# A change to a kernel

A Trainium2 kernel in raw Bass. Each change is traced through the code before it is run; then its result is given, and at the end why.

## The inputs

From the reference program:

~~~python
D_MODEL = 1024
BATCH = 1
SEQ = 256
DEPTH = 1
N_META = 16
RET_HEADS = 8
RET_QK_DIM = 128
RET_V_DIM = 128
RET_CHUNK = 128
ROPE_BASE = 10000.0
LRU_WIDTH = D_MODEL
LRU_BLOCKS = 4
LRU_BLOCK = LRU_WIDTH // LRU_BLOCKS
CONV_WIDTH = 4
LRU_C = 8.0
FFN_HIDDEN = ((8 * D_MODEL // 3 + 255) // 256) * 256
RET_QK = RET_HEADS * RET_QK_DIM
RET_V = RET_HEADS * RET_V_DIM
IN_COLS = 2 * RET_QK + 2 * RET_V + 2 * LRU_WIDTH + 2 * D_MODEL
NORM_EPS = 1e-6
CHUNK = 64
D_MIX = D_MODEL
D_MLSTM = D_MIX // 2
N_MLSTM_HEADS = 4
DH_MLSTM = D_MLSTM // N_MLSTM_HEADS
CONV_W = 4
D_GMLP = D_MIX - D_MLSTM
N_GMLP_GROUPS = 8
DG_GMLP = D_GMLP // N_GMLP_GROUPS
GMLP_BLOCK = 128
D_IN = 4 * D_MLSTM + 2 * N_MLSTM_HEADS + 2 * D_GMLP
N_EXPERT_GROUPS = 4
EXPERTS_PER_GROUP = 8
N_EXPERTS = N_EXPERT_GROUPS * EXPERTS_PER_GROUP
TOP_K = 2
D_FF_EXPERT = 512
MOE_BLOCK = 128
EPS = 1e-6
_drawn_inputs = setup_inputs
def setup_inputs(seed=0):
    out = dict(first_inputs(seed))
    for name, value in second_inputs(seed + 1).items():
        if name != "x":
            out[name + "_2"] = value
    return out
def setup_inputs(seed=0):
    import zlib
    import numpy as np
    out = dict(_drawn_inputs(seed))
    spreads = {}
    factors = {'lru_ba': 64.0,
     'lru_bx': 44.841,
     'b_igate_2': 64.0,
     'g_mlstm_out_2': 12.014,
     'g_gmlp_v_2': 49.28,
     'b_spatial_2': 64.0,
     'g_gmlp_out_2': 11.611,
     'b_router_group_2': 48.812,
     'b_router_expert_2': 24.703,
     'final_g_2': 8.382,
     'ffn_norm_w': 2.741,
     'norm2_g_2': 7.123}
    for name, (base, spread) in spreads.items():
        noise = np.random.default_rng([zlib.crc32(name.encode()), seed]).standard_normal(out[name].shape)
        drawn = base * np.exp(spread * noise) if base else spread * noise
        out[name] = __import__('jax').numpy.asarray(drawn.astype(out[name].dtype))
    for name, factor in factors.items():
        out[name] = (out[name] * factor).astype(out[name].dtype)
    return out
~~~

## The kernel

This version passes the check below. Parts that the changes do not touch are left out, as marked.

~~~python
from contextlib import ExitStack
import numpy as np
import concourse.bass as bass
from concourse import mybir
F32 = mybir.dt.float32
F32R = mybir.dt.float32r
ALU = mybir.AluOpType
ACT = mybir.ActivationFunctionType
AX = mybir.AxisListType
P = 128
D = 1024
KT = D // P
T = 256
NM = 16
# ... lines 15 to 22 left out
CAP = 64
NFIX = 4
PAIRS = (20, 16)
# ... lines 26 to 32 left out
def tables():
    f = np.float32
    inv = (f(10000.0) ** (-np.arange(0, 128, 2, dtype=f) / f(128))).astype(f)
    ang = (np.arange(TT, dtype=f)[:, None] * inv[None, :]).astype(f)
    cos, sin = np.cos(ang).astype(f), np.sin(ang).astype(f)
    rot = np.zeros((P, 2, TT), f)
    rot[:, 0] = np.concatenate([cos, cos], axis=1).T
    rot[:64, 1], rot[64:, 1] = sin.T, -sin.T
    logg = np.log(1.0 - 2.0 ** (-5.0 - np.arange(H1, dtype=np.float64)))
    d = np.arange(TT)[None, :] - np.arange(P)[:, None]
    dec = np.where(d[:, None, :] >= 0, np.exp(np.maximum(d, 0)[:, None, :] * logg[None, :, None]) * 128 ** -0.5, 0.0)
    tri = (np.arange(T)[None, :] >= np.arange(P)[:, None]).astype(f)
    neg = np.where(tri > 0, 0.0, -1.0e30).astype(f)
    sel = np.zeros((P, 4, P), f)
    for h in range(4):
        sel[h, h, :] = 1.0
    desc = np.zeros((P, 64), f)
    desc[:, 0:32] = np.arange(32, 0, -1)
    desc[:, 32:36] = np.arange(4, 0, -1)
    desc[:, 36] = -0.5
    desc[:, 37:64] = -0.5
    pl = np.zeros((P, 1024), f)
    pl[:, 0:128] = np.arange(P)[None, :] > np.arange(P)[:, None]
    pl[:, 128:256] = 1.0
    own = (np.arange(NE) < NFIX).astype(f)
    pl[:, 256:288] = own
    pl[:, 288:320] = own * CAP * np.arange(NE)
    pl[:, 320:352] = CAP * NFIX - CAP * own
    pl[:, 352:384] = 1.0
    pl[:, 384:896] = np.arange(512)
# ... lines 63 to 69 stand in the diff
    }
class Tally:
    def __init__(self, sem):
        self.sem, self.n = sem, 0
    def up(self):
        self.n += 1
        return 1
SPAN = [(0, NM), (NM, P), (NM + P, P)]
NW = 3
N_YN, N_CH, N_POS = 11, 20, 30
PROJ = [("lru0", (0, 1, 2, 3), (0, 1, 2, 3), "DDDD"), ("lru1", (0, 1, 2, 3), (4, 0, 1, 2), "DDDD"),
# ... lines 81 to 87 left out
        ("bl0", (1, 2), (0, 1), "DD"), ("bl1", (1, 2), (3, 4), "DD"),
        ("br0", (1, 2), (0, 1), "DD"), ("br1", (1, 2), (3, 4), "DD"),
        ("wo0", (1, 2), (0, 1), "DD"), ("wo1", (1, 2), (3, 4), "DD")]
PAIRED = {"wo0", "o20"}
COLUMNS = {"lru0", "lru1", "q0", "q1", "k0", "k1", "lg0", "lg1"}
for _j in range(7):
    if _j < 6:
        PROJ.append((f"g{_j}", (1, 2), (0, 1), "AA"))
    if _j == 5:
        PROJ.append((f"up{_j}", (1, 2), (2, 3), "DD"))
    if _j:
        PROJ.append((f"dn{_j - 1}", (1, 2), (), "--"))
    if _j < 5:
        PROJ.append((f"up{_j}", (1, 2), (2, 3), "DD"))
PROJ += [("qk0", (1, 2), (0, 1), "AD"), ("qk1", (1, 2), (3, 4), "AD"),
         ("ug", (1, 2), (0, 1), "AA"), ("vg", (1, 2), (3, 4), "AA"),
         ("vm", (1, 2), (0, 1), "AA"), ("so", (1, 2), (3, 4), "AA"),
         ("o20", (1, 2), (0, 1), "DD"), ("o21", (1, 2), (3, 4), "DD")]
# ... lines 106 to 127 left out
def build(nc, io, out):
    with ExitStack() as ctx:
        def sb(name, shape, dt=F32):
            return ctx.enter_context(nc.sbuf_tensor(name, shape, dt))
        def sem(name):
            return ctx.enter_context(nc.semaphore(name))
# ... lines 134 to 145 left out
        psum = [ctx.enter_context(nc.psum_tensor(f"pb{i}", [P, 512], F32)) for i in range(8)]
        with ExitStack() as cut:
            def sbr(name, shape):
                return cut.enter_context(nc.sbuf_tensor(name, shape, F32R))
# ... lines 150 to 152 left out
            st = cut.enter_context(nc.sbuf_tensor("st", [P, 4, 512], F32))
# ... lines 154 to 159 left out
        c1 = sb("c1", [P, 16])
        eid = sb("eid", [1, 40], mybir.dt.int32)
        live = sb("live", [1, 40], mybir.dt.int32)
        flag = sb("flag", [P, 1], mybir.dt.int32)
# ... lines 164 to 168 left out
        X = reg(0, 2048, 2)
# ... lines 170 to 203 left out
        XH = flat(al)[:, 0:2048].rearrange("p (a k q) -> p a k q", a=2, k=KT)
        XL = flat(bh).rearrange("p (a k q) -> p a k q", a=2, k=KT)
        XN = reg(5, 2048, 2).rearrange("p a (k q) -> p a k q", k=KT)
        X8 = X.rearrange("p a (q k) -> p a k q", k=KT)
        U, ONE, OWN, OWN64, START, ONE32, IOTA, ABOVE = (tab[:, a:b] for a, b in (
# ... lines 209 to 214 left out
        def prods(i):
            return st[:, i - 1, :]
        col, cuts, PAGE = {}, [], []
        for page, names in enumerate((ROWS0, ROWS1, ROWS2)):
            PAGE.append(sum(n for _, _, _, n in cuts))
            at = 0
            for name, n in names:
                col[name] = PAGE[page] + at
                cuts.append((name, page, at, n))
                at += n
        assert PAGE == [0, 8, P]
        n_page2 = at
# ... lines 227 to 235 left out
        s_desc, s_x, s_par, s_lru, s_c, s_dec = (sem(n) for n in ("d_desc", "d_x", "d_par", "d_lru", "d_c", "d_dec"))
        s_spa, s_c2, s_c3, s_out, s_fg = (sem(n) for n in ("d_spa", "d_c2", "d_c3", "d_out", "d_final_g"))
        s_ring = [sem(f"d_ring{i}") for i in range(NS + 5)]
        s_xc, s_first, s_mix = [sem("d_x_left"), sem("d_x_right")], [sem(f"d_first{i}") for i in range(4)], sem("d_mix")
        s_rots = sem("rot_scaled")
        s_part, s_parT, s_lpad, s_spl, s_spa_ = (sem(n) for n in ("par_turned", "par_columns", "lru_pad", "splus", "splus_act"))
        s_sq, s_nv, s_np, s_xs, s_nt, s_nh, s_nl = (sem(n) for n in (
            "squares", "mean", "rstd", "x_scaled", "x_turned", "x_hi", "x_lo"))
        s_hi, s_lo, s_mm = sem("w_hi"), sem("w_lo"), sem("w_products")
        s_ea, s_ev = sem("out_by_act"), sem("out_by_dve")
        s_conv, s_gm, s_gate = (sem(n) for n in ("conv", "gate_products", "gates"))
        s_rbc, s_rbt, s_rb = (sem(n) for n in ("scales_wide", "scales_turned", "scales_rows"))
        s_sa, s_sc, s_sqr = sem("scan_act"), sem("scan_dve"), sem("scan_sqrt")
        s_qk = sem("qkT")
        s_hs, s_hd, s_ho, s_hc = (sem(n) for n in ("head_scores", "head_decayed", "head_out", "head_copied"))
        s_zg, s_zm, s_zh, s_zl = (sem(n) for n in ("z_gelu", "z_product", "z_hi", "z_lo"))
        s_on, s_op, s_og = sem("o_mean"), sem("o_rstd"), sem("o_gated")
        s_gt, s_gh, s_gl = sem("go_turned"), sem("go_hi"), sem("go_lo")
        s_m, s_mt, s_mh, s_ml = sem("mixed"), sem("mixed_turned"), sem("mixed_hi"), sem("mixed_lo")
        s_ft, s_fh, s_fl, s_h2 = (sem(n) for n in ("hidden_turned", "hidden_hi", "hidden_lo", "residual"))
        s_f1, s_f1a, s_f1p = sem("final_dve"), sem("final_squares"), sem("final_rstd")
        s_dn, s_xh, s_xl = sem("down_half"), sem("x_normed_hi"), sem("x_normed_lo")
        s_w8h, s_w8l, s_gif, s_gia = sem("if_hi"), sem("if_lo"), sem("if_products"), sem("if_copied")
        s_qt, s_qc, s_cq, s_cs = sem("qk_turned"), sem("qk_copied"), sem("qk_conv"), sem("qk_silu")
        s_ra, s_rd, s_rc, s_rr = sem("rows_act"), sem("rows_dve"), sem("rows_turned"), sem("rows_columns")
        s_wt, s_ws = sem("ws_turned"), sem("ws_masked")
        s_ms, s_md, s_me, s_mo, s_my = (sem(n) for n in ("m_scores", "m_weights", "m_exp", "m_out", "m_scaled"))
        s_vs, s_vn, s_vp, s_sp, s_gy = (sem(n) for n in ("vg_squares", "vg_dve", "vg_rstd", "spatial", "gated"))
        s_y, s_yp, s_yt, s_yh, s_yl = (sem(n) for n in ("y_dve", "y_rstd", "y_turned", "y_hi", "y_lo"))
        s_one = sem("ones")
        s_lg, s_rt_d, s_rt_a, s_rk = sem("logits"), sem("route_dve"), sem("route_act"), sem("ranks")
        s_sel, s_gx, s_xga, s_xgd = sem("selected"), sem("gathered"), sem("gather_act"), sem("gather_dve")
        s_ch, s_sg, s_hp, s_htp, s_ht = (sem(n) for n in ("chunk_used", "silu", "hidden", "hid_turned", "hidT"))
# ... lines 269 to 274 stand in the diff
        assert N0 == len(PROJ)
        parts = []
        for i, (_, _, kn, _, n) in enumerate(chunks):
            if NAMES[i] in COLUMNS:
                parts.append([(i, b, KT, P) for b in range(4)])
                continue
            step = 1024 // n if n < 1024 else 1
            ks = list(range(0, kn, step))
            if i >= N0 - 2:
                ks = ks[2:] + ks[:2]
            parts.append([(i, k, min(step, kn - k), n) for k in ks])
# ... lines 286 to 290 left out
        for i in range(N0):
# ... lines 292 to 295 left out
            elif i == 0 or NAMES[i - 1] not in PAIRED:
# ... lines 297 to 299 left out
        for c, (p, *_) in enumerate(pieces):
# ... lines 301 to 305 left out
            elif c == PIECES[p][-1] and banks:
# ... lines 307 to 329 left out
            return slots[m % 8]
        def slot_view(s):
            if s < NS:
                return ring[:, s, :].rearrange("p (j n) -> p j n", j=2)
            if s == NS + 2:
                return R[:, 1:5:3, 0:2048]
            if s == NS + 4:
                return R[:, 3:10:6, 0:2048]
            if s == NS + 3:
# ... lines 339 to 345 stand in the diff
            v = slot_view(chunk_slot(m))
            if m % 6 < 4:
                return v[:, kk // 4, kk % 4 * 512:kk % 4 * 512 + 512]
            return v[:, kk // 2, kk % 2 * 1024:kk % 2 * 1024 + 1024]
        def chunk_here(m, NQ):
            s = chunk_slot(m)
            dense = len([i for i in range(1, N0) if i % NS == s]) if s < NS else 0
            loads = sum(2 if halves(x // 6, NQ) else 1 for x in range(m + 1) if chunk_slot(x) == s)
            return s_ring[s], 16 * dense + 16 * loads
# ... lines 355 to 380 left out
        def sync(e):
# ... lines 382 to 390 left out
            for name, page, at, n in cuts[1::2]:
                e.dma_start(prow[page][at:at + n, :], par_rows(name)).then_inc(s_par, 16)
# ... lines 393 to 399 left out
            def fixed(m, NQ):
                if not halves(m // 6, NQ):
# ... lines 402 to 406 left out
                for j in range(2):
                    v = w[2 * p + j].rearrange("(p k) n -> p k n", k=per)[:, k0:k0 + kn, :]
                    e.dma_start(chunk_view(m)[:, j], v).then_inc(s_ring[chunk_slot(m)], 16)
            e.wait_ge(s_lo, PIECES[N0 - 3][-1] + 1)
            fixed(0, PAIRS[0])
            e.wait_ge(s_y, N_YN)
            fixed(1, PAIRS[0])
            fixed(2, PAIRS[0])
            e.wait_ge(s_lo, PIECES[N0 - 2][-1] + 1)
            fixed(3, PAIRS[0])
            e.wait_ge(s_lo, PIECES[N0 - 1][-1] + 1)
            fixed(4, PAIRS[0])
# ... lines 419 to 423 left out
            def experts(NQ, ms):
                which, used = [None, None], [None, None]
                for m in ms:
                    e.wait_ge(s_ch, m - 7)
# ... lines 428 to 437 left out
                    if halves(p, NQ):
                        for j in range(2):
                            v = w[bass.ds(which[j], 1)].rearrange("a (p k) n -> p (a k) n", k=per)[:, k0:k0 + kn, :]
                            e.dma_start(chunk_view(m)[:, j], v, cond=used[j] == 1, cond_hint=True).then_inc(
# ... lines 442 to 447 left out
            def last(NQ):
                e.wait_ge(s_ch, 6 * (NQ - 2))
                e.dma_start(fg, io["final_g_2"].rearrange("(a n) -> a n", a=1).partition_broadcast(P)[:, 0, :]).then_inc(s_fg, 16)
                for i in range(2):
                    e.wait_ge(s_ln, 7 + i)
                    e.dma_start(out[0, i * P:(i + 1) * P, :], X[:, i, :]).then_inc(s_out, 16)
                e.wait_ge(s_out, 32)
            experts(PAIRS[1], range(8, 6 * COMMON))
            e.wait_ge(s_cf, 2)
# ... lines 457 to 463 left out
        def gpsimd(e):
# ... lines 465 to 509 left out
            e.dma_start(c40, io["blocks"]).then_inc(s_c3, 16)
# ... lines 511 to 515 left out
        def tensor(e):
# ... lines 517 to 541 left out
            def columns(name, q, x):
                c, b = pieces_of(name)[q], PROJ[NAMES.index(name)][2][q]
                a, at = (0, 0) if name[0] == "k" or name[:3] == "lru" else (NM, 256 * (q % 2) if name[0] == "q" else 0)
# ... lines 545 to 558 left out
            def norm_turn():
                for k in range(KT):
# ... lines 561 to 566 left out
                    at = 0
# ... lines 568 to 698 left out
            def x_turn(name, j0, banks):
                for i in (1, 2):
                    e.wait_ge(*OUT[name, i])
                turn4(banks[0], X, j0).then_inc(s_nt, 2)
                turn4(banks[1], X, j0 + 2).then_inc(s_nt, 2)
# ... lines 704 to 774 left out
            turn4(2, X, 0).then_inc(s_nt, 2)
            turn4(6, X, 2).then_inc(s_nt, 2)
            e.wait_ge(s_h2, 4)
            turn4(5, X, 4).then_inc(s_nt, 2)
            turn4(7, X, 6).then_inc(s_nt, 2)
# ... lines 780 to 918 left out
            CH = st[:, 0, :].rearrange("p (a i n) -> p a i n", a=8, i=2)[:, 6]
            e.wait_ge(s_rt_d, N_CH)
            e.wait_ge(s_c3, 32)
            e.matmul(psum[1][:, 32:96].rearrange("p (a n) -> p a n", a=2), ONE,
                     CH[:, 0:1, :].broadcast_to([P, 2, 32]), start=True, stop=False)
            e.matmul(psum[1][:, 32:64], U, CH[:, 1, :], start=False, stop=False)
            e.matmul(psum[1][:, 64:96], ONE, CH[:, 1, :], start=False, stop=True)
            e.matmul(psum[1][:, 0:32], U, CH[:, 0, :], start=True, stop=True).then_inc(s_rk, 1)
            def experts(NQ, pairs):
                SEL, SELT, WCOL, XG, YH, YL, SW, HP, HT = expert_tiles()
                NG = NQ // 2
# ... lines 930 to 935 stand in the diff
                        if kk % 2:
                            e.wait_ge(s_xga, 2 * g + kk // 2 + 1)
                        elif g == 1 and kk == 0:
                            e.wait_ge(s_xga, 2)
                        else:
                            e.wait_ge(s_ypd, 2 * (2 * (g - 1) + kk // 2))
                    for k in (2 * kk, 2 * kk + 1):
                        for i in range(2):
                            for x in (XL, XH):
                                t = e.matmul(psum[b][:, (k % 2) * 256:(k % 2 + 1) * 256], x[:, i, k, :], SEL[:, g % 2, i, :],
                                             start=i == 0 and x is XL, stop=i == 1 and x is XH)
                    t.then_inc(s_gx, 1)
                def weights_turn(g):
                    e.wait_ge(s_sw, 4 * g + 4)
                    e.wait_ge(s_hp, 2 * g + 1)
                    for c in range(2):
                        for i in range(2):
                            t = turn(psum[1][:, (2 * c + i) * P:(2 * c + i + 1) * P], SW[:, i, c * P:(c + 1) * P], P)
                    t.then_inc(s_swp, 1)
                def products(m, b):
                    p, h = m // 6, m % 6 // 2
                    g, off = p // 2, (p % 2) * P
                    w = chunk_view(m)
                    e.wait_ge(*chunk_here(m, NQ))
                    for k in range(4):
                        kk = 4 * h + k
                        e.wait_ge((s_xga, s_xgd)[kk // 2 % 2], 2 * g + kk // 4 + 1)
                        for j in range(2):
                            t = e.matmul(psum[b][64 * j:64 * j + 64, :], XG[g % 2][:, kk, off + 64 * j:off + 64 * j + 64],
                                         w[:, j, k, :], start=kk == 0, stop=kk == 7)
                    t.then_inc(s_ch, 1)
                def whole(p, x, b):
                    g, off = p // 2, (p % 2) * P
                    for j in range(2):
                        e.wait_ge(*chunk_here(6 * p + 2 * x + j, NQ))
                    for kk in range(KT):
                        e.wait_ge((s_xga, s_xgd)[kk // 2 % 2], 2 * g + kk // 4 + 1)
                        for j in range(2):
                            t = e.matmul(psum[b][64 * j:64 * j + 64, :], XG[g % 2][:, kk, off + 64 * j:off + 64 * j + 64],
                                         chunk_row(6 * p + 2 * x + j, kk), start=kk == 0, stop=kk == 7)
                    t.then_inc(s_ch, 2)
                def whole_down(p, more):
                    e.wait_ge(s_ht, p + 1)
                    for j in range(2):
                        e.wait_ge(*chunk_here(6 * p + 4 + j, NQ))
                    for n in range(2):
                        if n and more:
                            e.wait_ge(s_xgd, 2 * (p // 2 + 1) + p % 2 + 1)
                        elif n:
                            e.wait_ge(s_ypd, 2 * p)
                        for kk in range(4):
                            for j in range(2):
                                t = e.matmul(psum[3 - n][64 * j:64 * j + 64, :], HT[:, kk, 64 * j:64 * j + 64],
                                             chunk_row(6 * p + 4 + j, kk)[:, 512 * n:512 * n + 512], start=kk == 0,
                                             stop=kk == 3)
                    t.then_inc(s_ch, 2)
# ... lines 992 to 999 left out
                    t.then_inc(s_htp, 1)
                def combine(p, i):
                    e.wait_ge(s_swt, p // 2 + 1)
                    e.wait_ge(s_ypd, 2 * p + 2)
                    for n in range(2):
                        for y in (YL, YH):
                            t = e.matmul(psum[4 + 2 * i + n][:, :], SELT[:, p % 2, i * P:(i + 1) * P],
                                         y[:, n * 512:(n + 1) * 512], start=p == 0 and y is YL, stop=False)
                    t.then_inc(s_cb, 1)
# ... lines 1009 to 1025 stand in the diff
                            for y in (YL, YH):
                                t = e.matmul(psum[4 + 2 * i + n][:, :], SELT[:, p % 2, i * P:(i + 1) * P],
                                             y[:, n * 512:(n + 1) * 512], start=False, stop=y is YH)
                        t.then_inc(s_cb, 1)
                def down(p, more):
                    e.wait_ge(s_ht, p + 1)
                    for c in range(2):
                        m = 6 * p + 4 + c
                        w = chunk_view(m)
                        e.wait_ge(*chunk_here(m, NQ))
                        for n in range(2):
                            if c == 0 and n == 1:
                                if more:
                                    e.wait_ge(s_xgd, 2 * (p // 2 + 1) + p % 2 + 1)
                                elif p:
                                    e.wait_ge(s_ypd, 2 * p)
                            for k in range(2):
                                kk = 2 * c + k
                                for j in range(2):
                                    t = e.matmul(psum[3 - n][64 * j:64 * j + 64, :], HT[:, kk, 64 * j:64 * j + 64],
                                                 w[:, j, k, 512 * n:512 * n + 512], start=kk == 0, stop=kk == 3)
                        t.then_inc(s_ch, 1)
                for p in pairs:
# ... lines 1049 to 1052 left out
                    if not halves(p, NQ):
# ... lines 1054 to 1057 left out
                    for h in range(2) if halves(p, NQ) else ():
# ... lines 1059 to 1063 left out
                            e.wait_ge(s_swt, p // 2 + 1)
                        products(6 * p + 2 * h + 1, 1)
                    if more:
                        gather(g, 2 * (p % 2))
                    if p:
                        combine(p - 1, 0)
                    hidden_turn(p)
                    if more:
                        gather(g, 2 * (p % 2) + 1)
                    if p:
# ... lines 1074 to 1087 stand in the diff
            with e.If(over == 1):
                experts(PAIRS[0], range(COMMON, PAIRS[0]))
            with e.Else():
                experts(PAIRS[1], range(COMMON, PAIRS[1]))
        def expert_tiles():
            SW, WCOL = R[:, 6, 512:1024].rearrange("p (i n) -> p i n", i=2), sml[:, 16:18]
            XG = [R[:, a, 0:2048].rearrange("p (k n) -> p k n", k=8) for a in (2, 5)]
            YH, YL = flat(bl)[:, 0:1024], flat(bl)[:, 1024:2048]
            HT = tmpb[:, 1, :].rearrange("p (k n) -> p k n", k=4)
            return sel2[:, :, :, :], selt[:, :, :], WCOL, XG, YH, YL, SW, tmpb[:, 0, :], HT
        def scalar(e):
# ... lines 1099 to 1102 left out
            def hi():
# ... lines 1104 to 1110 left out
                elif c == PIECES[i][0]:
# ... lines 1112 to 1128 left out
            for name, page, at, n in cuts[0::2]:
                e.dma_start(prow[page][at:at + n, :], par_rows(name)).then_inc(s_par, 16)
# ... lines 1131 to 1138 left out
            for i in range(3):
# ... lines 1140 to 1145 left out
                total(xm if i == 0 else X[:, i - 1, :], sml[0:m, i:i + 1], m).then_inc(s_sq, 1)
# ... lines 1147 to 1285 left out
            for i in (1, 2):
                e.wait_ge(*OUT["wo1", i])
                e.wait_ge(s_sq, 2 + i)
                total(X[:, i - 1, :], sml[:, i:i + 1]).then_inc(s_sq, 1)
# ... lines 1290 to 1325 left out
            for i in range(2):
# ... lines 1327 to 1330 left out
                total(X[:, i, :], sml[:, 108 + i:109 + i]).then_inc(s_f1a, 1)
# ... lines 1332 to 1404 left out
            for i in (1, 2):
                e.wait_ge(*OUT["o21", i])
                e.wait_ge(*((s_sq, 6) if i == 2 else (s_vs, 2)))
                total(X[:, i - 1, :], sml[:, i:i + 1]).then_inc(s_sq, 1)
            e.wait_ge(s_np, 5)
            for i in range(2):
                e.activation(XH[:, i], X8[:, i], Copy, scale=sml[:, 1 + i:2 + i]).then_inc(s_xh, 1)
                e.activation(XN[:, i], X8[:, i], Copy, scale=sml[:, 1 + i:2 + i]).then_inc(s_xh, 1)
            M = st[:, 0, :].rearrange("p (a i n) -> p a i n", a=8, i=2)
            e.wait_ge(s_rx, 1)
            e.activation(M[:, 3, :, 0:4], M[:, 3, :, 4:8], ACT.Exp).then_inc(s_rt_a, 1)
            e.wait_ge(s_rx, 2)
            e.activation(c1[:, 14:16], c1[:, 14:16], ACT.Exp).then_inc(s_rt_a, 1)
            def experts(NQ, pairs):
                SEL, SELT, WCOL, XG, YH, YL, SW, HP, HT = expert_tiles()
                NG = NQ // 2
                def gather_out(g, kk):
                    e.wait_ge(s_gx, 4 * g + kk + 1)
                    if g >= 2:
                        e.wait_ge(s_ch, 12 * g - 14)
                    for k in (2 * kk, 2 * kk + 1):
                        t = e.activation(XG[g % 2][:, k, :], psum[2][:, (k % 2) * 256:(k % 2 + 1) * 256], Copy,
                                         scale=g2rows[:, k:k + 1])
                    t.then_inc(s_xga, 1)
                for p in pairs:
# ... lines 1430 to 1434 left out
                    e.wait_ge(s_ch, 6 * p + (3 if halves(p, NQ) else 2))
# ... lines 1436 to 1443 left out
                    for n in range(2):
                        e.wait_ge(s_ch, 6 * p + 5 + n if p == NQ - 1 else 6 * p + 6)
                        e.activation(YH[:, n * 512:(n + 1) * 512], psum[3 - n][:, :], Copy,
                                     scale=WCOL[:, p % 2:p % 2 + 1]).then_inc(s_ypa, 1)
            def last():
                for i in range(2):
# ... lines 1450 to 1452 left out
                    total(X[:, i, :], sml[:, 110 + i:111 + i]).then_inc(s_la, 1)
            experts(PAIRS[1], range(COMMON))
            e.wait_ge(s_cf, 2)
# ... lines 1456 to 1462 left out
        def vector(e):
            mult, add, sub = ALU.mult, ALU.add, ALU.subtract
            state = [0]
            def lo():
# ... lines 1467 to 1472 left out
                e.tensor_tensor(cut_view(wl, c), ring_piece(c), cut_view(wh, c), sub).then_inc(s_lo, 1)
            def two(g, dst, src, b, sem_in, sem_out):
                e.wait_ge(sem_in, g + 1)
                e.tensor_tensor(dst, psum[b][:, :].rearrange("p (a b) -> p a b", a=2), src, sub).then_inc(sem_out, 1)
            def mean(v, n):
                return e.tensor_scalar(v, v, 1.0 / n, EPS, mult, add)
            def norm_lo(k):
                e.wait_ge(s_nh, k + 1)
                e.scalar_tensor_tensor(al[:, k, :], psum[3 + k % 5][:, 0:TT], pc("mix_norm_w", k), ah[:, k, :], mult,
                                       sub).then_inc(s_nl, 1)
            def x_lo(r, j0, b, scale):
                e.wait_ge(s_nh, 8 * r + j0 + 2)
                for k in (j0, j0 + 1):
                    e.scalar_tensor_tensor(al[:, k, 0:T], psum[b][:, (k - j0) * T:(k - j0 + 1) * T], pc(scale, k), ah[:, k, 0:T],
                                           mult, sub).then_inc(s_nl, 1)
# ... lines 1488 to 1523 left out
            def scales_wide():
                e.wait_ge(s_np, 3)
                for i in range(3):
                    m = SPAN[i][1]
                    e.tensor_copy(tmpb[0:m, 0, i * P:(i + 1) * P], sml[0:m, i:i + 1].broadcast_to([m, P])).then_inc(s_rbc, 1)
# ... lines 1529 to 1680 left out
            def z_lo(k):
                e.wait_ge(s_zh, k + 1)
                e.tensor_tensor(bl[:, k, :], zf[:, k, :], bh[:, k, :], sub).then_inc(s_zl, 1)
            def o_norm(i):
# ... lines 1685 to 1689 left out
                e.tensor_tensor(o3, o3, ssq[:, i, :].unsqueeze(2).broadcast_to([P, 8, P]), mult).then_inc(s_og, 1)
# ... lines 1691 to 1765 left out
            def hidden_lo(j):
                nk = (512 if j < 5 else 256) // P
                for i in (1, 2):
                    at = (slice(None), slice(4 * (j % 2), 4 * (j % 2) + nk), slice((i - 1) * P, i * P))
                    e.wait_ge(s_fh, 2 * j + i)
                    e.tensor_tensor(bl[at], psum[1 + i][:, 0:nk * P].rearrange("p (a c) -> p a c", a=nk), bh[at],
                                    sub).then_inc(s_fl, 1)
# ... lines 1773 to 1815 left out
            e.tensor_tensor(wl8[:, :, :], wif, wh8[:, :, :], sub).then_inc(s_w8l, 1)
            s1, ss = sml[:, 108:110], sml[:, 1:3]
            def scales(q):
                if q == 0:
                    e.wait_ge(s_c2, 80)
                    for i in range(2):
                        e.wait_ge(s_h2, 3 + i)
                        e.tensor_tensor(XS[:, i, :], X[:, i, :], fnw, mult).then_inc(s_f1, 1)
                    e.wait_ge(s_f1a, 2)
                    mean(s1, D).then_inc(s_f1, 1)
                if q == 2:
                    e.wait_ge(s_f1p, 1)
                    e.wait_ge(s_f1a, 4)
                    e.tensor_tensor(ss, ss, s1, mult).then_inc(s_f1, 1)
                    e.wait_ge(s_f1, 4)
                    e.tensor_tensor(ss, ss, s1, mult).then_inc(s_f1, 1)
                    e.wait_ge(s_f1, 5)
                    mean(ss, D).then_inc(s_f1, 1)
                    for i in range(2):
                        e.tensor_scalar(X[:, i, :], XS[:, i, :], s1[:, i:i + 1], None, mult).then_inc(s_f1, 1)
                if q == 3:
                    e.wait_ge(s_f1p, 2)
                    e.tensor_tensor(ss, ss, s1, mult).then_inc(s_f1, 1)
# ... lines 1839 to 1872 left out
            e.scalar_tensor_tensor(rows(1), rows(1), 0.0, rows(2), ALU.min, sub).then_inc(s_rd, 1)
# ... lines 1874 to 1876 left out
            e.tensor_tensor(rows(5), rows(0), rows(4), sub).then_inc(s_rd, 1)
# ... lines 1878 to 1885 left out
            def ws_mask(half):
                e.wait_ge(s_wt, half + 1)
                e.tensor_tensor(WS[:, 4 * half:4 * half + 4, :], psum[6 + half][:, :].rearrange("p (g t) -> p g t", g=4),
                                tri.rearrange("p (a t) -> p a t", a=1).broadcast_to([P, 4, P]), mult).then_inc(s_ws, 1)
# ... lines 1890 to 1943 left out
            def squares(half, sums, n, at):
                v = Y[:, :, 512 * half:512 * half + 512]
                e.tensor_tensor(sq, v, v, mult).then_inc(s_y, 1)
                e.wait_ge(s_y, at + 1)
                e.tensor_reduce(sums, sq.rearrange("p a (g c) -> p (a g) c", g=512 // n), AX.X, add).then_inc(s_y, 1)
                e.wait_ge(s_y, at + 2)
                mean(sums, n).then_inc(s_y, 1)
            def normed(half, sums, n):
                g_ = 512 // n
                for i in range(2):
                    v = Y[:, i, 512 * half:512 * half + 512].rearrange("p (g c) -> p g c", g=g_)
                    e.tensor_tensor(v, v, sums[:, g_ * i:g_ * i + g_].unsqueeze(2).broadcast_to([P, g_, n]),
# ... lines 1956 to 1975 left out
            def y_lo(g, j0, b):
                e.wait_ge(s_yh, g + 1)
                for j in (j0, j0 + 1):
                    s_ = pc("g_mlstm_out_2", j) if j < 4 else pc("g_gmlp_out_2", j - 4)
                    t = e.scalar_tensor_tensor(bl[:, j, :], psum[b][:, (j - j0) * 256:(j - j0 + 1) * 256], s_, bh[:, j, :],
                                               mult, sub)
# ... lines 1982 to 2008 left out
            L = st[:, 1, 0:72].rearrange("p (i n) -> p i n", i=2)
            M = st[:, 0, :].rearrange("p (a i n) -> p a i n", a=8, i=2)
            route = Tally(s_rt_d)
            def step(op):
                op.then_inc(s_rt_d, route.up())
                e.wait_ge(s_rt_d, route.n)
            def both(c):
                return c1[:, c:c + 2]
            def wide(c, n):
                return c1[:, c:c + 2].unsqueeze(2).broadcast_to([P, 2, n])
            e.wait_ge(s_c, 144)
            e.wait_ge(s_lg, 1)
            e.wait_ge(s_np, 5)
            e.scalar_tensor_tensor(L[:, 0, :], psum[0][:, 0:36], sml[:, 1:2], rb[:, :], mult, add)
            step(e.scalar_tensor_tensor(L[:, 1, :], psum[1][:, 0:36], sml[:, 2:3], rb[:, :], mult, add))
            Lg, Le = L[:, :, 0:4], L[:, :, 4:36]
# ... lines 2025 to 2031 stand in the diff
            step(e.tensor_tensor(G, G, dg4, mult))
            step(e.tensor_reduce(both(2), G, AX.X, ALU.max))
            step(e.tensor_tensor(G, G, wide(2, 4), ALU.is_equal))
            A, OH1, OH2, CH = M[:, 2], M[:, 4], M[:, 5], M[:, 6]
            def x4(v):
                return v.rearrange("p i (g n) -> p i g n", g=4)
            step(e.tensor_scalar(B4, G, 1.0, BIG, sub, mult))
            e.tensor_tensor(x4(A)[:, 0], x4(Le)[:, 0], B4[:, 0, :].unsqueeze(2).broadcast_to([P, 4, 8]), add)
            step(e.tensor_tensor(x4(A)[:, 1], x4(Le)[:, 1], B4[:, 1, :].unsqueeze(2).broadcast_to([P, 4, 8]), add))
            def first_max(oh, c):
                step(e.tensor_reduce(both(c), A, AX.X, ALU.max))
                step(e.tensor_tensor(oh, A, wide(c, 32), ALU.is_equal))
                step(e.tensor_tensor(oh, oh, d32, mult))
                step(e.tensor_reduce(both(c + 2), oh, AX.X, ALU.max))
                step(e.tensor_tensor(oh, oh, wide(c + 2, 32), ALU.is_equal))
            first_max(OH1, 6)
            step(e.scalar_tensor_tensor(A, OH1, -BIG, A, mult, add))
            first_max(OH2, 10)
            step(e.tensor_tensor(CH, OH1, OH2, add))
# ... lines 2051 to 2057 stand in the diff
                return v.rearrange("p (a n) -> p a n", a=1).broadcast_to([P, 2, 32])
# ... lines 2059 to 2098 stand in the diff
                    e.wait_ge(s_swp, g)
                e.tensor_scalar(q, c1[:, 0:4], -256.0 * g, None, add).then_inc(s_pg, 1)
                e.wait_ge(s_pg, g + 1)
                for i in range(2):
                    w = SW[:, i, :]
                    e.tensor_scalar(w, iota, q[:, i:i + 1], c1[:, 12 + i:13 + i], ALU.is_equal, mult)
                    if i:
                        e.wait_ge(s_sw, 4 * g + 2)
                    e.tensor_scalar(S2, iota, q[:, 2 + i:3 + i], c1[:, 14 + i:15 + i], ALU.is_equal, mult).then_inc(s_sw, 1)
                    e.wait_ge(s_sw, 4 * g + 2 * i + 1)
                    e.tensor_tensor(w, w, S2, add).then_inc(s_sw, 1)
            def gather_out(g, kk):
                b = 3 if g == 0 else 2
                e.wait_ge(s_gx, 4 * g + kk + 1)
                if g >= 2:
                    e.wait_ge(s_ch, 12 * g - 14)
                for k in (2 * kk, 2 * kk + 1):
                    t = e.tensor_scalar(XG[g % 2][:, k, :], psum[b][:, (k % 2) * 256:(k % 2 + 1) * 256], g2rows[:, k:k + 1],
                                        None, mult)
                t.then_inc(s_xgd, 1)
            def block_experts():
                n = 12
                cmp = R[0:1, 6, 1024:1024 + 32 * n].rearrange("p (b e) -> p b e", b=n)
                ef = R[0:1, 6, 2088:2088 + 40 - NFIX]
                for r in range(3):
                    at = NFIX + n * r
                    if r:
                        e.wait_ge(s_eid, 2 * r)
                    e.tensor_tensor(cmp, c40[0:1, at:at + n].unsqueeze(2).broadcast_to([1, n, 32]),
                                    CI[0:1, :].rearrange("p (a n) -> p a n", a=1).broadcast_to([1, n, 32]),
                                    ALU.is_ge).then_inc(s_eid, 1)
                    e.wait_ge(s_eid, 2 * r + 1)
                    e.tensor_reduce(ef[:, n * r:n * r + n], cmp, AX.X, add).then_inc(s_eid, 1)
# ... lines 2132 to 2139 stand in the diff
            e.tensor_scalar(both(12), both(14), 1.0, None, add).then_inc(s_rw, 1)
            e.wait_ge(s_rw, 2)
            e.reciprocal(both(4), both(4)).then_inc(s_rw, 1)
            e.reciprocal(both(12), both(12)).then_inc(s_rw, 1)
            e.wait_ge(s_rw, 4)
# ... lines 2145 to 2151 stand in the diff
            gather_out(0, 3)
            def experts(NQ, pairs):
                NG = NQ // 2
                def weights_out(g):
                    e.wait_ge(s_swp, g + 1)
                    if g:
                        e.wait_ge(s_cb, 4 * g)
                    e.tensor_reduce(WCOL, psum[1][:, :].rearrange("p (c t) -> p c t", c=2), AX.X, ALU.max)
                    e.tensor_scalar(SELT, psum[1][:, :].rearrange("p (c t) -> p c t", c=2), 0.0, None,
                                    ALU.is_gt).then_inc(s_swt, 1)
                for p in pairs:
# ... lines 2163 to 2169 left out
                    e.wait_ge(s_ch, 6 * p + 4)
# ... lines 2171 to 2175 left out
                    if p:
                        e.wait_ge(s_ch, 6 * p)
                    e.tensor_copy(HT, psum[3][:, :].rearrange("p (k n) -> p k n", k=4)).then_inc(s_ht, 1)
                    if more:
                        gather_out(g, 2 * (p % 2) + 1)
# ... lines 2181 to 2184 left out
                    for n in range(2):
                        e.wait_ge(s_ypa, 2 * p + n + 1)
                        e.scalar_tensor_tensor(YL[:, n * 512:(n + 1) * 512], psum[3 - n][:, :], WCOL[:, p % 2:p % 2 + 1],
                                               YH[:, n * 512:(n + 1) * 512], mult, sub).then_inc(s_ypd, 1)
            def last(NQ):
                for n in range(2):
                    e.wait_ge(s_cb, 2 * NQ - 1 + n)
                    for i in range(2):
                        v = X[:, i, n * 512:(n + 1) * 512]
# ... lines 2194 to 2198 left out
                for i in range(2):
                    e.wait_ge(s_lp, i + 1)
                    e.scalar_tensor_tensor(X[:, i, :], X[:, i, :], sml[:, 110 + i:111 + i], fg, mult, mult).then_inc(s_ln, 1)
            experts(PAIRS[1], range(COMMON))
            over = e.value_load(flag[0:1, 0:1], min_val=0, max_val=1)
            with e.If(over == 1):
                experts(PAIRS[0], range(COMMON, PAIRS[0]))
                last(PAIRS[0])
            with e.Else():
                experts(PAIRS[1], range(COMMON, PAIRS[1]))
                last(PAIRS[1])
# ... lines 2210 to 2235 left out
~~~

## The check

Each version is built for the chip and then run in the instruction-level simulator with its race detector on. The run must end, and the outputs must be finite and agree with the reference within bounds. A version can fail by a data race, a semaphore race, a deadlock, NaN or inf, wrong values, a read of memory that it has not written, or a refusal by the build. The simulator fills memory that was never written with NaN and refuses most reads of bytes that still belong to an earlier tile.

## Change 1, to the kernel above

~~~diff
--- before.py
+++ after.py
@@ -63,7 +63,8 @@
     above = np.tile(np.arange(4, dtype=f) * CAP, (NE, 1))
     above[:NFIX, 0] = BIG
     pl[:, 896:1024] = above.reshape(1, 128)
-    blocks = np.tile(np.arange(40, dtype=f) - NFIX, (1, 1))
+    at = np.arange(40, dtype=f)
+    blocks = (at + np.where((at >= 12) & (at < 14), 18, np.where((at >= 14) & (at < 32), -2, 0)) - NFIX).astype(f)[None, :]
     return {
         "rot": rot.reshape(P, 2 * TT), "dec": dec.astype(f).reshape(P, H1 * TT),
         "neg": neg, "tri": tri[:, 0:P], "sel": sel.reshape(P, 512), "desc": desc, "place": pl, "blocks": blocks, "ident": np.eye(P, dtype=f),
@@ -269,6 +270,7 @@
         s_ypa, s_ypd, s_cb, s_sw, s_swp, s_swt = (sem(n) for n in (
             "down_act", "down_dve", "combined", "sel_weights", "sel_turned", "swT"))
         s_pg, s_rx, s_rw, s_cf = (sem(n) for n in ("weight_positions", "route_exp_in", "route_weights", "route_flag"))
+        s_pl, s_f0 = sem("slots_places"), sem("first_slots")
         s_eid, s_ln, s_lp, s_la = sem("block_experts"), sem("last_dve"), sem("last_rstd"), sem("last_squares")
         chunks = weight_chunks(io)
         N0 = len(chunks)
@@ -339,7 +341,7 @@
                 return R[:, 7:9, :].rearrange("p a b -> p (a b)")[:, 0:4096].rearrange("p (j n) -> p j n", j=2)
             return ext[:, (s - NS) * 4096:(s - NS + 1) * 4096].rearrange("p (j n) -> p j n", j=2)
         def halves(p, NQ):
-            return p in (0, NQ - 1)
+            return p in (0, NQ - 2, NQ - 1)
         def chunk_view(m):
             return slot_view(chunk_slot(m)).rearrange("p j (k n) -> p j k n", k=4 if m % 6 < 4 else 2)
         def chunk_row(m, kk):
@@ -930,6 +932,15 @@
                 def gather(g, kk):
                     b = 2 + kk % 2 if g == 0 else 2
                     e.wait_ge(s_sel, 5 * g + 5)
+                    if g == 0 and kk == 0:
+                        for k in (0, 1):
+                            o = psum[b][:, k * 256:(k + 1) * 256]
+                            for i, x in ((0, XL), (0, XH), (1, XH)):
+                                e.matmul(o, x[:, i, k, :], SEL[:, 0, i, :], start=i == 0 and x is XL, stop=False)
+                            e.wait_ge(s_xl, 2)
+                            t = e.matmul(o, XL[:, 1, k, :], SEL[:, 0, 1, :], start=False, stop=True)
+                        t.then_inc(s_gx, 1)
+                        return
                     if g == 0 and kk >= 2:
                         e.wait_ge((s_xga, s_xgd)[kk % 2], 1)
                     if g:
@@ -1009,17 +1020,17 @@
                 def last_down(p):
                     e.wait_ge(s_ht, p + 1)
                     e.wait_ge(s_ypd, 2 * p)
-                    for n in range(2):
-                        for c in range(2):
-                            w = chunk_view(6 * p + 4 + c)
-                            if n == 0:
-                                e.wait_ge(*chunk_here(6 * p + 4 + c, NQ))
+                    for c in range(2):
+                        w = chunk_view(6 * p + 4 + c)
+                        e.wait_ge(*chunk_here(6 * p + 4 + c, NQ))
+                        for n in range(2):
                             for k in range(2):
                                 kk = 2 * c + k
                                 for j in range(2):
                                     t = e.matmul(psum[3 - n][64 * j:64 * j + 64, :], HT[:, kk, 64 * j:64 * j + 64],
                                                  w[:, j, k, 512 * n:512 * n + 512], start=kk == 0, stop=kk == 3)
-                        t.then_inc(s_ch, 1)
+                            if c:
+                                t.then_inc(s_ch, 1)
                     for n in range(2):
                         e.wait_ge(s_ypd, 2 * p + 1 + n)
                         for i in range(2):
@@ -1074,14 +1085,14 @@
                         combine(p - 1, 1)
                     if p % 2 == 0:
                         weights_turn(p // 2)
-                    if p == 0:
+                    if p == NQ - 1:
+                        last_down(p)
+                    elif halves(p, NQ):
                         down(p, more)
-                    elif p < NQ - 1:
+                    else:
                         whole_down(p, more)
-                    else:
-                        last_down(p)
-            e.wait_ge(s_rt_d, N_POS)
-            e.wait_ge(s_xl, 2)
+            e.wait_ge(s_xh, 4)
+            e.wait_ge(s_xl, 1)
             experts(PAIRS[1], range(COMMON))
             e.wait_ge(s_cf, 2)
             over = e.value_load(flag[0:1, 0:1], min_val=0, max_val=1)
@@ -2025,7 +2036,6 @@
             G, B4, E4, D4 = M[:, 0, :, 0:4], M[:, 0, :, 4:8], M[:, 3, :, 0:4], M[:, 3, :, 4:8]
             dg4 = desc[:, 32:36].rearrange("p (a n) -> p a n", a=1).broadcast_to([P, 2, 4])
             d32 = desc[:, 0:32].rearrange("p (a n) -> p a n", a=1).broadcast_to([P, 2, 32])
-            e.memset(st[:, 1, 256:257], 0.0)
             step(e.tensor_reduce(both(0), Lg, AX.X, ALU.max))
             step(e.tensor_tensor(G, Lg, wide(0, 4), ALU.is_equal))
             e.tensor_tensor(D4, Lg, wide(0, 4), sub).then_inc(s_rx, 1)
@@ -2051,7 +2061,7 @@
             assert route.n == N_CH
             e.tensor_tensor(both(14), both(10), both(6), sub).then_inc(s_rx, 1)
             CE, CI, BH, DD = M[:, 0, 0, :], M[:, 0, 1, :], M[:, 1, 0, :], M[:, 1, 1, :]
-            CMP, EX = st[:, 1, 128:256].rearrange("p (e c) -> p e c", e=32), st[:, 1, 256:288]
+            CMP, EX = U.rearrange("p (e c) -> p e c", e=32), ONE[:, 0:32]
             RK, SUM, PV = psum[1][:, 0:64].rearrange("p (i n) -> p i n", i=2), M[:, 7], M[:, 2]
             tot = psum[1][:, 64:96]
             def row(v):
@@ -2059,40 +2069,22 @@
             def left_over(i):
                 e.wait_ge(s_xh, 2 * i + 2)
                 e.tensor_tensor(XL[:, i], XN[:, i], XH[:, i], sub).then_inc(s_xl, 1)
-            left_over(0)
-            e.wait_ge(s_rk, 1)
-            step(e.tensor_tensor(CMP, tot.unsqueeze(2).broadcast_to([P, 32, 4]), ABOVE.rearrange("p (e c) -> p e c", e=32),
-                                 ALU.is_gt))
-            step(e.tensor_reduce(CE, CMP, AX.X, add))
-            step(e.tensor_tensor_scan(EX[:, 1:32], ONE32[:, 0:31], CE[:, 0:31], 0.0, mult, add))
-            e.tensor_tensor_scan(CI, ONE32, CE, 0.0, mult, add).then_inc(s_cf, 1)
-            step(e.scalar_tensor_tensor(BH, EX, float(CAP), START, mult, add))
-            e.wait_ge(s_cf, 1)
-            e.tensor_scalar(flag[:, :], CI[:, 31:32], float(2 * PAIRS[1] - NFIX), None, ALU.is_gt).then_inc(s_cf, 1)
-            step(e.tensor_tensor(DD, OWN, BH, mult))
-            e.tensor_tensor(SUM, RK, row(BH), add)
-            step(e.tensor_tensor(DD, OWN64, DD, sub))
-            step(e.scalar_tensor_tensor(PV, RK, float(CAP), row(DD), ALU.is_lt, mult))
-            step(e.tensor_tensor(PV, PV, SUM, add))
-            OH = M[:, 4:6]
-            step(e.tensor_tensor(OH, OH, PV.unsqueeze(1).broadcast_to([P, 2, 2, 32]), mult))
-            step(e.tensor_reduce(c1[:, 0:4].rearrange("p (a i) -> p a i", a=2), OH, AX.X, add))
-            assert route.n == N_POS
             SEL, SELT, WCOL, XG, YH, YL, SW, HP, HT = expert_tiles()
             S2 = R[:, 6, 0:256]
             pg = [sml[:, 4:8], sml[:, 24:28]]
             iota = IOTA[:, 0:256]
             def select(g):
-                q = pg[0]
-                e.tensor_scalar(q, c1[:, 0:4], -256.0 * g, None, add).then_inc(s_sel, 1)
+                q, slot = pg[0], iota if g else IOTA[:, 1:257]
+                if g:
+                    e.tensor_scalar(q, c1[:, 0:4], -256.0 * g, None, add).then_inc(s_sel, 1)
                 e.wait_ge(s_sel, 5 * g + 1)
                 if g >= 2:
                     e.wait_ge(s_gx, 4 * (g - 1))
                 for i in range(2):
                     s1 = SEL[:, g % 2, i, :]
-                    e.tensor_scalar(s1, iota, q[:, i:i + 1], None, ALU.is_equal).then_inc(s_sel, 1)
+                    e.tensor_scalar(s1, slot, q[:, i:i + 1], None, ALU.is_equal).then_inc(s_sel, 1)
                     e.wait_ge(s_sel, 5 * g + 2 * i + 2)
-                    e.scalar_tensor_tensor(s1, iota, q[:, 2 + i:3 + i], s1, ALU.is_equal, add).then_inc(s_sel, 1)
+                    e.scalar_tensor_tensor(s1, slot, q[:, 2 + i:3 + i], s1, ALU.is_equal, add).then_inc(s_sel, 1)
             def select_weights(g):
                 q = pg[1]
                 if g:
@@ -2132,8 +2124,40 @@
                 e.wait_ge(s_eid, 6)
                 e.tensor_scalar(eid[:, NFIX:40], ef, float(NE - 1), None, ALU.min).then_inc(s_eid, 1)
                 e.tensor_scalar(live[:, NFIX:40], ef, float(NE - 1), None, ALU.is_le).then_inc(s_eid, 1)
+            def first_slots():
+                OH0 = M[:, 7, 0, 0:16].rearrange("p (a i e) -> p a i e", a=2, i=2)
+                N4, V4 = (M[:, 7, 1, 8 * a:8 * a + 8].rearrange("p (i e) -> p i e", i=2) for a in range(2))
+                e.scalar_tensor_tensor(N4, RK[:, :, 0:NFIX], 1.0, row(OWN64)[:, :, 0:NFIX], add, add).then_inc(s_f0, 1)
+                e.wait_ge(s_f0, 1)
+                e.scalar_tensor_tensor(V4, RK[:, :, 0:NFIX], float(CAP), N4, ALU.is_lt, mult).then_inc(s_f0, 1)
+                e.wait_ge(s_f0, 2)
+                e.tensor_tensor(OH0, M[:, 4:6, :, 0:NFIX], V4.unsqueeze(1).broadcast_to([P, 2, 2, NFIX]), mult).then_inc(s_f0, 1)
+                e.wait_ge(s_f0, 3)
+                e.tensor_reduce(pg[0].rearrange("p (a i) -> p a i", a=2), OH0, AX.X, add).then_inc(s_sel, 1)
+            left_over(0)
+            e.wait_ge(s_rk, 1)
+            e.memset(EX[:, 0:1], 0.0)
+            first_slots()
             select(0)
             left_over(1)
+            step(e.tensor_tensor(CMP, tot.unsqueeze(2).broadcast_to([P, 32, 4]), ABOVE.rearrange("p (e c) -> p e c", e=32),
+                                 ALU.is_gt))
+            step(e.tensor_reduce(CE, CMP, AX.X, add))
+            step(e.tensor_tensor_scan(EX[:, 1:32], ONE32[:, 0:31], CE[:, 0:31], 0.0, mult, add))
+            e.tensor_tensor_scan(CI, ONE32, CE, 0.0, mult, add).then_inc(s_cf, 1)
+            step(e.scalar_tensor_tensor(BH, EX, float(CAP), START, mult, add))
+            gather_out(0, 1)
+            e.wait_ge(s_cf, 1)
+            e.tensor_scalar(flag[:, :], CI[:, 31:32], float(2 * PAIRS[1] - NFIX), None, ALU.is_gt).then_inc(s_cf, 1)
+            step(e.tensor_tensor(DD, OWN, BH, mult))
+            e.tensor_tensor(SUM, RK, row(BH), add)
+            step(e.tensor_tensor(DD, OWN64, DD, sub))
+            step(e.scalar_tensor_tensor(PV, RK, float(CAP), row(DD), ALU.is_lt, mult))
+            step(e.tensor_tensor(PV, PV, SUM, add))
+            OH = M[:, 4:6]
+            step(e.tensor_tensor(OH, OH, PV.unsqueeze(1).broadcast_to([P, 2, 2, 32]), mult))
+            step(e.tensor_reduce(c1[:, 0:4].rearrange("p (a i) -> p a i", a=2), OH, AX.X, add))
+            assert route.n == N_POS
             e.wait_ge(s_rt_a, 1)
             e.tensor_reduce(both(4), E4, AX.X, add).then_inc(s_rw, 1)
             e.wait_ge(s_rt_a, 2)
@@ -2145,7 +2169,17 @@
             e.tensor_tensor(both(12), both(12), both(4), mult).then_inc(s_rw, 1)
             e.wait_ge(s_rw, 5)
             e.tensor_tensor(both(14), both(12), both(14), mult).then_inc(s_rw, 1)
-            gather_out(0, 1)
+            c4, t4 = c1[:, 0:4], [M[:, 7, 0, 4 * a:4 * a + 4] for a in range(3)]
+            e.tensor_scalar(t4[0], c4, 12.0 * CAP, 2.0 * CAP, ALU.is_ge, mult)
+            e.tensor_scalar(t4[1], c4, 30.0 * CAP, -20.0 * CAP, ALU.is_ge, mult).then_inc(s_pl, 1)
+            e.tensor_scalar(t4[2], c4, 32.0 * CAP, 18.0 * CAP, ALU.is_ge, mult).then_inc(s_pl, 1)
+            e.wait_ge(s_pl, 1)
+            e.tensor_tensor(t4[0], t4[0], t4[1], add).then_inc(s_pl, 1)
+            e.wait_ge(s_pl, 2)
+            e.tensor_tensor(t4[2], t4[2], c4, add).then_inc(s_pl, 1)
+            e.wait_ge(s_pl, 4)
+            e.tensor_tensor(c4, t4[0], t4[2], add).then_inc(s_pl, 1)
+            e.wait_ge(s_pl, 5)
             select(1)
             e.wait_ge(s_rw, 6)
             select_weights(0)
~~~

### Trace

1. The hunks, in order.
- `blocks`: values at indices 12..13 gain 18, and values at 14..31 lose 2.
- Two semaphores are added, `s_pl` and `s_f0`.
- `halves` now also covers pair NQ-2.
- `gather(0, 0)` gets its own path: banks 2, XL/XH, `s_xl` at 2, one `s_gx`.
- `last_down`: the c loop goes outside the n loop, over banks 3 and 2.
- The dispatch of `down`, `whole_down` and `last_down` changes.
- TensorE's waits before `experts` change from `s_rt_d` N_POS and `s_xl` 2 to `s_xh` 4 and `s_xl` 1.
- VectorE: the `memset` of `st` is dropped, and CMP and EX move into U and ONE.
- `select(0)` uses `IOTA[:, 1:257]`, and `first_slots` is added.
- The position chain moves behind `select(0)`/`left_over(1)`, with `gather_out(0, 1)` inside it.
- A remap of `c1[:, 0:4]` through `t4` is added before `select(1)`.

2. Does the renumbering agree on both sides? Table entry 12 names old block 30, entry 13 old block 31, and entry 14 old block 12, up to entry 31, old block 29. In slots, a position in old block 12..29 gains 2*64. One in block 30 or 31 gains 128 - 1280 = -1152, which is 18 blocks back, to 12 or 13. From block 32 on the sum is 128 - 1280 + 1152 = 0. The two are inverse and the sums are exact in fp32.

3. Is the `t4` chain ordered? `t4[1]` raises `s_pl` to 1, and `t4[2]` to 2. The sum into `t4[0]` waits for 1 and raises it to 3; `t4[2] + c4` waits for 2 and raises it to 4; the write of c4 waits for 4 and raises it to 5; `select(1)` follows a wait at 5. `t4[0]` has no increment of its own, but its successor on the strict FIFO VectorE queue carries one. The bytes lie in SUM, `M[:, 7]`, whose last reader (the PV add) is a waited `step`. This closes.

4. Does `first_slots` give the same first 256 slots? N4 = rank + 1 + 64e for e in 0..3. V4 zeroes it when rank >= 64. OH0 picks the chosen expert, and the reduce yields slot+1 or 0. IOTA columns 1..256 hold 1..256, so 0 matches nothing. Each operation has at most one PSUM input. The `s_f0` values 1, 2, 3 and then `s_sel` 1 line up; the four selects make `s_sel` 5, which `gather(0, ·)` awaits.

5. CMP and EX now overwrite U and ONE. Their printed readers are the rank matmuls; `e.wait_ge(s_rk, 1)` follows the last of these and precedes every write. CMP takes 32*4 = 128 columns, which is the width of U. `EX[:, 0:1]` gets the memset before the scan fills 1..31. ONE32 is a separate piece of the table. Closed.

6. `gather(0, 0)`: for k=0, XL0 starts, XH0 and XH1 add, then XL1 after `s_xl` 2. The start for k=1 clears bits of bank 2 only after k=0's group is complete. `left_over(1)` directly follows `select(0)` on VectorE, so `s_xl` 2 arrives. XH is complete by `s_xh` 4.

7. `last_down` interleaves banks 3 and 2, each with start at kk=0 and stop at kk=3. Halves j at partitions 0 and 64 use different quadrants. Only c=1 increments, first for n=0 and then for n=1, matching ScalarE's `6 * p + 5 + n`. `s_ht` p + 1 and `s_ypd` 2p free both banks beforehand.

8. Pair 14 under NQ=16 now takes the halved path: four products and two down steps still give six `s_ch`, and ScalarE's 6p+3 is the third product, the last one into bank 0. The condition above `e.wait_ge(s_swt, p // 2 + 1)` is left out, as is COMMON. Whether pair 14 would wait for its own later `weights_turn(7)`, or whether the over path counts loads differently, cannot be settled from the printed lines.

9. The removed wait `s_rt_d` N_POS also protected bank 1. Who still reads `psum[1]`? RK is `psum[1][:, 0:64]` and tot is `psum[1][:, 64:96]`. After the change the VectorE order is: `first_slots` (RK), `select(0)`, `left_over(1)`, CMP (tot), CE, EX, CI, BH, then `gather_out(0, 1)`, then flag, DD, `e.tensor_tensor(SUM, RK, row(BH), add)`, DD, `e.scalar_tensor_tensor(PV, RK, ...)`. So two RK reads come after the `s_xgd` increment to 1.

10. When may TensorE write bank 1? The first such write is `products(1, 1)` in pair 0, reached with h=0. Its waits are `chunk_here(1, NQ)`, a DMA count, and for kk 0..3 `(s_xga, s_xgd)[kk // 2 % 2]` at 2*0 + 0 + 1 = 1. So `s_xga` 1 comes from ScalarE, and `s_xgd` 1 comes from `gather_out(0, 1)`. The gathers before it need `s_sel` 5, `s_xl` 2, `s_xga` 1 and `s_xgd` 1. None of these follows the SUM or PV reads.

11. Could another wait order them? The `s_swt` wait in the unseen branch cannot apply to pair 0, since `weights_turn(0)` comes later on the same queue. `products(0, 0)` writes bank 0 and is awaited by nobody on VectorE here. The chunk loads `fixed(0)` and `fixed(1)` depend on `s_lo` and `s_y`, both earlier. `s_cf` 2, after the flag operation, is awaited by TensorE only after the common experts, and it precedes PV anyway. In the second half, kk >= 4 needs `s_xgd` 2, from `gather_out(0, 3)`, which lies behind PV; but that is h=1, after `products(1, 1)` with h=0 has already written bank 1.

12. The write covers `psum[1][0:64, :]` and `[64:128, :]`, all 512 columns, so it includes columns 0..63 that SUM and PV read. The Trainium skill's PSUM page says engines must be kept apart by semaphores per bank and quadrant, and that the chip neither arbitrates nor stalls. TensorE has the gather matmuls and `products(0, 0)` to do first, so the reads would often win on time, but nothing orders them. Values could well come out right in one schedule; the pair stays unordered in every one.

13. Weighing: the remap, the shifted slots, the reused tables and the last down step all hold. Pair 14's hidden condition leaves some possibility of a deadlock. The fault that follows from printed lines is the loss of N_POS: RK reads of bank 1 by VectorE against `products(1, 1)` by TensorE. It arises in pair 0, before anything in pair 14. The forecast is a data race on PSUM bank 1.

Verdict before the run: it fails with a data race (chance of passing: 8 in 100).

### Result

The version failed with a data race.

~~~text
PsumBankConflict: PSUM bank conflict (core 0): DVE READ(pb1) and the earlier PE WRITE(pb1) both use PSUM bank 1, partitions 0-31, and nothing orders them: the earlier instruction is PE instruction #3137 and engine DVE is only synchronized with PE instructions through #3126.
Prior Instruction I-9078 :  PE Matmult wait:S[gather_act]>=1 out=[dt.float32@pb1_set:[[512, 64], [1, 512]]] in=[dt.float32@R_set+15912:[[22000, 128], [1, 512]], dt.float32@R_set+4656:[[22000, 128], [1, 64]]] start_tensor_calc=False stop_tensor_calc=False tile_size=(128, 64) tile_position=(0, 0) 
Current Instruction I-4687 : DVE TensorTensor wait:S[route_dve]>=25 out=[dt.float32@st_set+448:[[2048, 128], [1, 64]]] in=[dt.float32@pb1_set:[[512, 128], [1, 64]], dt.float32@st_set+64:[[2048, 128], [0, 2], [1, 32]]] op=AluOpType.add 
~~~

## Trying a fix

Steps 9 to 12 found this. I-4687, waiting for `route_dve` 25, is the `SUM` add reading `RK`; I-9078, waiting for `gather_act` 1 with start false, is a matmul of `products(1, 1)`. The repair must make the first bank 1 product wait for the position chain; the early gathers then stay early.

~~~diff
--- before.py
+++ after.py
@@ -1074,4 +1074,6 @@
                         if p % 2 and h == 0:
                             e.wait_ge(s_swt, p // 2 + 1)
+                        if p == 0 and h == 0:
+                            e.wait_ge(s_rt_d, N_POS)
                         products(6 * p + 2 * h + 1, 1)
                     if more:
~~~

`N_POS` comes after both late `RK` reads, so every bank 1 product follows them. The chain needs only `s_gx` 2 from TensorE, whose gather likely precedes this wait on its queue, so no cycle shows. Ten steps after `N_CH` still reach 30. What remains is the hidden `s_swt` condition for pair 14 and the value of `COMMON`: a deadlock or a wrong load count there could appear next, but the printed counts agree. Chance of passing: 85 in 100.

The patched version passed the check.

The run confirms that this wait orders both late `RK` reads before `products(1, 1)`; the patched version was not run on a chip. It cures the fault, giving up overlap between bank 1's first products and the position chain. It waits three steps beyond the PV comparison, step 27. The forecast's "needs only `s_gx` 2 from TensorE" omits the earlier `s_rk` 1. The gather's place was a guess at left-out lines. The `s_swt` condition that the forecast calls hidden stands in the patch's own context, `if p % 2 and h == 0`, so pair 14, being even, skips that wait. The over branch stays unproven.

## Why change 1 failed

TensorE's `e.wait_ge(s_rt_d, N_POS)` before `experts` had kept it off bank 1 until the whole position chain had read it.

The deciding rule is in the simulator's message and in the Trainium skill's PSUM page: two engines on one bank and quadrant must be ordered. A chip is at risk too: an overlap raises `PSUM_COLLISION`, and an earlier write destroys the ranks.

The trace in hindsight. The forecast before the first run was right. Steps 9 to 11 decided it.

Step 11, "kk >= 4 needs `s_xgd` 2", does not hold for kk 4 and 5, which wait for `s_xga` 2; of these four, 6 and 7 wait for `s_xgd` 2. The conclusion stands.

Step 12's guess "the reads would often win on time" did not hold in this run, where the PE write was the earlier access.

Step 10, "The gathers before it need", rested on left-out lines. The gap from #3126 to #3137 is 11 matmuls: likely eight of `products(0, 0)`, two at kk = 0 and one at kk = 1. So gathers (0, 2) and (0, 3) likely come later.

Step 8's doubt about pair 14 is settled by the patch's context for the `s_swt` wait. For the load counts it is settled only for the checked input and the branch it takes, where the patched version keeps the new `halves` and passes.

To carry over. When a wait placed before a whole phase is weakened and its producer chain moved later, list each PSUM bank and quadrant that the chain still reads or writes and find, before another engine's first access to it in the phase, a wait that follows the chain's last access.
